# A change to a kernel

A Trainium2 kernel in raw Bass. Each change is traced through the code before it is run; then its result is given, and at the end why.

## The inputs

From the reference program:

~~~python
D_MODEL = 1024
BATCH = 1
SEQ = 256
DEPTH = 1
ATT_HEADS = 8
HEAD_DIM = 64
ATT_WIDTH = ATT_HEADS * HEAD_DIM
CONV_GROUPS = 8
CONV_WIDTH = D_MODEL - ATT_WIDTH
CONV_K = 3
FFN_CONV_K = 3
D_FF = 2816
Q_BLOCK = 128
RMS_EPS = 1e-6
IN_COLS = 3 * ATT_WIDTH + 3 * CONV_WIDTH + 2 * D_MODEL
IN_SPLITS = (ATT_WIDTH, 2 * ATT_WIDTH, 3 * ATT_WIDTH,
             3 * ATT_WIDTH + CONV_WIDTH, 3 * ATT_WIDTH + 2 * CONV_WIDTH,
             3 * ATT_WIDTH + 3 * CONV_WIDTH, 3 * ATT_WIDTH + 3 * CONV_WIDTH + D_MODEL)
GDN_HEADS = 8
GDN_DK = 128
GDN_DV = 128
GDN_CONV = 4
GDN_CHUNK = 64
FOX_HEADS = 8
FOX_DH = 128
FOX_BLOCK = 128
D_FF_2 = 4 * D_MODEL
EPS = 1e-6
GDN_QK_W = GDN_HEADS * GDN_DK
GDN_V_W = GDN_HEADS * GDN_DV
FOX_W = FOX_HEADS * FOX_DH
IN_SPLITS_2 = (GDN_QK_W, GDN_QK_W, GDN_V_W, GDN_V_W, GDN_HEADS, GDN_HEADS,
             FOX_W, FOX_W, FOX_W, FOX_HEADS, D_MODEL, D_MODEL)
N_IN = sum(IN_SPLITS_2)
_drawn_inputs = setup_inputs
def setup_inputs(seed=0):
    out = dict(first_inputs(seed))
    for name, value in second_inputs(seed + 1).items():
        if name != "x":
            out[name + "_2"] = value
    return out
def setup_inputs(seed=0):
    import zlib
    import numpy as np
    out = dict(_drawn_inputs(seed))
    spreads = {}
    factors = {'norm_mix_g_2': 7.848,
     'gdn_norm_g_2': 8.0,
     'fox_q_norm_g_2': 21.394,
     'fox_k_norm_g_2': 8.0,
     'norm_mlp_g_2': 16.811}
    for name, (base, spread) in spreads.items():
        noise = np.random.default_rng([zlib.crc32(name.encode()), seed]).standard_normal(out[name].shape)
        drawn = base * np.exp(spread * noise) if base else spread * noise
        out[name] = __import__('jax').numpy.asarray(drawn.astype(out[name].dtype))
    for name, factor in factors.items():
        out[name] = (out[name] * factor).astype(out[name].dtype)
    return out
~~~

## The kernel

This version passes the check below. Parts that the changes do not touch are left out, as marked.

~~~python
from contextlib import ExitStack
import concourse.bass as bass
from concourse import mybir
F32 = mybir.dt.float32
F32R = mybir.dt.float32r
ALU = mybir.AluOpType
ACT = mybir.ActivationFunctionType
AX = mybir.AxisListType.X
P = 128
T = 256
D = 1024
DC = D // P
NH = 8
# ... lines 14 to 17 left out
NEG = -1e30
KB = 1024
NRAW = 3
NW = 3
AHEAD = 2
MAIN = 3
class Queue:
    def __init__(self, sem, in_turn=False):
# ... lines 26 to 32 stand in the diff
                continue
            sem, v = t
            if self.seen.get(sem.name, 0) < v:
                self.seen[sem.name] = v
                self.prog.append(lambda e, s=sem, v=v: e.wait_ge(s, v))
    def do(self, fn, *toks, sig=True):
        self.wait(toks)
        if self.in_turn and self.n:
            self.wait([self.now()])
        if not sig:
            self.prog.append(fn)
            return None
        self.n += 1
        self.prog.append(lambda e, s=self.sem: fn(e).then_inc(s, 1))
        return (self.sem, self.n)
# ... lines 48 to 52 left out
def two_blocks(nc, x, norm_mix_pre, w_in, conv_mix_w, w_att_branch, w_conv_branch, w_out, norm_mix_post,
# ... lines 54 to 57 left out
    with ctx:
        base = 16640
# ... lines 60 to 71 left out
        RAW = [fixed(f"raw{i}", [P, 8, 256]) for i in range(NRAW)]
        WH = [fixed(f"wh{i}", [P, 8, 256], F32R) for i in range(NW)]
        WL = [fixed(f"wl{i}", [P, 8, 256], F32R) for i in range(NW)]
        XH = fixed("xh", [P, 8, T], F32R)
        XL = fixed("xl", [P, 8, T], F32R)
        XRES = fixed("xres", [P, 2, D])
        XS = fixed("xs", [P, 2, D])
        FG = fixed("fg", [P, 2, D])
        GP = fixed("gp", [P, D])
        ident = fixed("ident", [P, P])
        ones = fixed("ones", [P, P])
        TRI = fixed("tri", [P, P])
# ... lines 84 to 91 left out
        COLS = fixed("cols", [P, 276])
        ss = fixed("ss", [P, 4])
        rs = fixed("rs", [P, 4])
        npow = fixed("npow", [P, 16])
# ... lines 96 to 98 left out
        DEC = fixed("dec", [P, 4, 8])
        CG = {"mix": 0, "ffn": 8, "mix2": 16, "mlp2": 24, "cmix": 32, "gn": 44, "fq": 45, "fk": 46,
              "cfa": 47, "cfg": 113, "gdn": 179}
        R0 = off["p"]
        assert base + R0 + 80 * KB <= nc.sbuf_usable_end, (base + R0 + 80 * KB, nc.sbuf_usable_end)
        def reg(name, shape, kb, dt=F32):
            return at(name, shape, R0 + kb * KB, dt)
# ... lines 106 to 112 stand in the diff
        def tr(o, i, *toks, sig=False):
            return pe.do(lambda e: e.transpose(o, i, ident[:]), *toks, sig=sig)
        def afn(o, i, f, *toks, **kw):
            return act.do(lambda e: e.activation(o, i, f, **kw), *toks)
        def tt(q, o, a, b, op, *toks):
            return q.do(lambda e: e.tensor_tensor(o, a, b, op), *toks)
        def ts(q, o, a, s1, s2, op0, op1, *toks):
            if op1 is None:
                return q.do(lambda e: e.tensor_scalar(o, a, s1, None, op0), *toks)
            return q.do(lambda e: e.tensor_scalar(o, a, s1, s2, op0, op1), *toks)
        def stt(o, a, s, b, op0, op1, *toks):
            return dve.do(lambda e: e.scalar_tensor_tensor(o, a, s, b, op0, op1), *toks)
# ... lines 125 to 128 left out
        n_dma = [0]
        def load(q, dst, src):
            s = sem(f"ld{n_dma[0]}")
            n_dma[0] += 1
            q.prog.append(lambda e: e.dma_start(dst, src).then_inc(s, 16))
# ... lines 134 to 143 stand in the diff
        chunks = "a (c p) -> (a c) p"
        row(R1[0:8, :], norm_mix_pre.rearrange(chunks, p=P))
        row(R1[8:16, :], norm_ffn_pre.rearrange(chunks, p=P))
        row(R1[16:24, :], norm_mix_g_2.rearrange(chunks, p=P))
        row(R1[24:32, :], norm_mlp_g_2.rearrange(chunks, p=P))
        row(R1[32:44, :], conv_mix_w[0].rearrange(chunks, p=P))
        row(R1[44:45, :], gdn_norm_g_2)
        row(R1[45:46, :], fox_q_norm_g_2)
        row(R1[46:47, :], fox_k_norm_g_2)
        for k in range(3):
            row(R2[22 * k:22 * k + 22, :], conv_ffn_w[0, k:k + 1, 0:DFF1].rearrange(chunks, p=P))
            row(R3[22 * k:22 * k + 22, :], conv_ffn_w[0, k:k + 1, DFF1:2 * DFF1].rearrange(chunks, p=P))
        row(R4[0:96, :], gdn_conv_w_2[0].rearrange(chunks, p=P))
        hb_in = [load(act, hb[:, i, :], v[0].partition_broadcast(P))
                 for i, v in enumerate((gdn_dt_bias_2, gdn_a_log_2, fox_f_bias_2))]
        def setm(ap, v, *toks):
            return pool.do(lambda e: e.memset(ap, v), *toks)
        def sel(ap, cmp, fill, base_, pattern, cm, *toks):
            return pool.do(lambda e: e.affine_select(out=ap, in_=ap, compare_op=cmp, fill=fill, base=base_,
                                                     pattern=pattern, channel_multiplier=cm), *toks)
        k = setm(ident[:], 0.0)
        c_id = sel(ident[:], ALU.not_equal, 1.0, 0, [[-1, P]], 1, k)
        c_np = setm(npow[:], -0.5)
        c_on = setm(ones[:], 1.0)
        k = setm(TRI[:], 1.0)
        c_tri = sel(TRI[:], ALU.is_ge, 0.0, 0, [[-1, P]], 1, k)
        late = []
        def late_constants():
            k = setm(UF[:], 1.0)
            late.append(sel(UF[:], ALU.is_ge, 0.0, 0, [[1, P]], -1, k))
            for m, cmp, b_, st, cm in ((UI, ALU.is_ge, 0, 1, -1), (USM, ALU.is_gt, 0, 1, -1), (UL, ALU.is_gt, 0, -1, 1)):
# ... lines 175 to 178 left out
                else:
                    late.append(setm(m[64:128, 0:64], 0.0, k))
            k = setm(ONEB[:], 0.0)
            late.append(setm(ONEB[0:64, 0, :], 1.0, k))
            late.append(setm(ONEB[64:128, 1, :], 1.0, k))
            k = setm(MK3[:], 0.0)
            for b in (0, 256):
                late.append(sel(MK3[:, b:b + 128], ALU.is_ge, NEG, 0, [[-1, P]], 1, k))
            k = setm(ML[:], 0.0)
            for i, b in enumerate((2, 4, 8, 16, 32)):
                nb = P // (2 * b)
                v = ML[:, i, :].rearrange("p (n z b) -> p n z b", z=2, b=b)[:, :, 0, :]
                k2 = setm(v, -1.0, k)
                k2 = sel(v, ALU.is_ge, 0.0, -b, [[-2 * b, nb], [0, b]], 1, k2)
                late.append(sel(v, ALU.is_ge, 0.0, 2 * b - 1, [[2 * b, nb], [0, b]], -1, k2))
            k = setm(M1T[:], 0.0)
            v = M1T[:].rearrange("p (n z) -> p n z", z=2)[:, :, 1]
            late.append(sel(v, ALU.not_equal, -1.0, 0, [[-2, 64]], 1, k))
        raw_sem = [sem(f"rw{i}") for i in range(NRAW)]
        raw_cnt = [0] * NRAW
        raw_free = [[] for _ in range(NRAW)]
        w_free = [[] for _ in range(NW)]
# ... lines 201 to 207 stand in the diff
            sp.wait(raw_free[s])
            raw_cnt[s] += 16
            dst, src = RAW[s][:, 0:u["kc"], :], u["src"]
            sp.prog.append(lambda e: e.dma_start(dst, src).then_inc(raw_sem[s], 16))
            u["raw"] = (raw_sem[s], raw_cnt[s])
        def do_prep(i):
            u = units[i]
            s, w, kc = i % NRAW, i % NW, u["kc"]
            u["ready"] = []
            half = (kc + 1) // 2
            for a, b in ((0, half), (half, kc)):
                h = afn(WH[w][:, a:b, :], RAW[s][:, a:b, :], ACT.Copy, u["raw"], w_free[w])
# ... lines 220 to 235 stand in the diff
        def run_units():
            for i, u in enumerate(units):
                while state["load"] < min(len(units), i + AHEAD + NRAW):
                    if state["load"] - state["prep"] >= NRAW:
                        break
                    do_load(state["load"])
                    state["load"] += 1
                while state["prep"] < min(len(units), i + AHEAD + 1):
# ... lines 244 to 251 left out
                if u["before"]:
                    u["before"]()
                w, kc, k0 = i % NW, u["kc"], u["k0"]
                bk = state["bank"] % MAIN
                if u["first"]:
                    pe.wait(bank_free[bk])
                whole = u["first"] and u["last"]
                tok = None
# ... lines 260 to 267 stand in the diff
                            wh, wl = wh[:, c * P:(c + 1) * P], wl[:, c * P:(c + 1) * P]
                            trio = ((wh, xh), (wh, xl), (wl, xh))
                        else:
                            xh, xl = xh[:, c * P:(c + 1) * P], xl[:, c * P:(c + 1) * P]
                            trio = ((xh, wh), (xh, wl), (xl, wh))
                        for j, (l, r) in enumerate(trio):
# ... lines 274 to 310 stand in the diff
        def split(hi, lo, src, toks, free=(), q=None):
# ... lines 312 to 317 stand in the diff
            return xt_tok[q]
        qT = reg("qT", [P, 4, T], 0)
        kT = reg("kT", [P, 4, T], 4)
        vS = reg("vS", [P, 2, 512], 8)
        ccs = [reg(f"ccs{i}", [P, 2, T], 12 + 2 * i) for i in range(2)]
        pp = reg("pp", [P, 2, T], 16)
        cvy = reg("cvy", [P, 2, T], 18)
        att = [[reg(f"at{n}{i}", [P, 384], 25 + 1.5 * (2 * n + i)) for i in range(2)] for n in range(4)]
        ycH = reg("ycH", [P, 4, T], 37, F32R)
        ycL = reg("ycL", [P, 4, T], 41, F32R)
        oH = reg("oH", [P, 4, T], 45, F32R)
        oL = reg("oL", [P, 4, T], 49, F32R)
        sga = reg("sga", [P, 8, T], 53)
# ... lines 331 to 356 stand in the diff
                                                  ACT.Copy, scale=scale), t)
                tk[key, i] = k
                return [k]
            return evac
        for i in range(2):
            unit(w_cols(w, 0, 8, A0 + 256 * i), 8, "B", XH, XL, xt_of, keep(qT, "q", i, 0.125))
        for i in range(2):
            unit(w_cols(w, 0, 8, A1 + 256 * i), 8, "B", XH, XL, xt_of, keep(kT, "k", i))
        for i in range(2):
            def v_evac(ps, t, i=i):
                k = afn(vS[:, :, 256 * i:256 * i + 256], ps[:].rearrange("p (a n) -> p a n", a=2), ACT.Copy, t)
                tk["v", i] = k
                return [k]
            unit(w_cols(w, 0, 8, A2 + 256 * i), 8, "A", XH, XL, xt_of, v_evac)
        def cc_evac(ps, t):
            k = afn(ccs[0][:].rearrange("p c t -> p (c t)"), ps[:], ACT.Copy, t, tk.get("pp"))
            tk["cc"] = k
            return [k]
        def cx_evac(i):
            def evac(ps, t):
                c0 = CG["cmix"]
# ... lines 378 to 466 stand in the diff
            unit(w_cols(w, 0, 8, C2 + 256 * i), 8, "B", XH, XL, xt_of, cx_evac(i))
            unit(w_cols(w, 0, 8, C0 + 256 * i), 8, "B", XH, XL, xt_of, cb_evac(i))
        def gate_evac(dst, key, i, f=ACT.Sigmoid):
            def evac(ps, t):
                k = afn(dst, ps[:].rearrange("p (c t) -> p c t", c=2), f, t, tk.get(("free", key, i)))
                tk[key, i] = k
# ... lines 473 to 479 stand in the diff
                       sgc[i % 2][:].rearrange("p c t -> p (c t)"), ALU.mult, t, tk["gc", i])
                tk["free", "gc", i + 2] = k
                tk["mc", i] = k
                return [k]
# ... lines 484 to 495 stand in the diff
                sl = slice(2 * i, 2 * i + 2)
                m = mt[i % 2]
                if i == 0:
# ... lines 499 to 515 stand in the diff
            def evac(ps, t):
                qs = []
                for a in range(2):
                    qs.append(afn(FG[:, a, 256 * i:256 * i + 256], ps[:, a * 256:(a + 1) * 256], ACT.Square, t,
                                  tk.get("fg_free"), accum_out=gv_[:, 11, a, i:i + 1]))
                g = GP[:, 256 * i:256 * i + 256]
                k = tt(dve, FG[:, :, 256 * i:256 * i + 256], ps[:].rearrange("p (a n) -> p a n", a=2), mid(g, 2), ALU.mult,
                       qs, tk[gtok])
                tk[key, i] = [qs, k]
                return [k]
            return evac
        def post_norm(key):
            al = [tk[key, i] for i in range(4)]
            r = [dve.do(lambda e, a=a: e.tensor_reduce(ss[:, a:a + 1], gv_[:, 11, a, 0:4], AX, ALU.add), al)
                 for a in range(2)]
            k = ts(pool, rs[:, 0:2], ss[:, 0:2], 1.0 / D, 1e-6, ALU.mult, ALU.add, r)
            k = tt(pool, rs[:, 2:4], rs[:, 0:2], npow[:, 0:2], ALU.pow, k)
            return [stt(XRES[:, a, :], FG[:, a, :], rs[:, 2 + a:3 + a], XRES[:, a, :], ALU.mult, ALU.add, k, al)
                    for a in range(2)]
        tk["g_post"] = load(sp, GP[:], norm_mix_post[0].partition_broadcast(P))
        for i in range(4):
            unit(w_cols(w_out[0], 0, 8, 256 * i), 8, "A", XH, XL, m_of, post_evac(i, "po", "g_post"))
        fH = reg("fH", [P, FC1, T], 0, F32R)
        fL = reg("fL", [P, FC1, T], 22, F32R)
        ya = [reg(f"ya{i}", [P, 2, T], 44 + 2 * i) for i in range(2)]
        yg = [reg(f"yg{i}", [P, 2, T], 48 + 2 * i) for i in range(2)]
        f_tok = [None] * FC2
        def second_norm():
# ... lines 544 to 547 left out
            sp.wait(k)
# ... lines 549 to 552 left out
        def conv_evac(dst, cbase, nch, taps, c0, key, fin):
            def evac(ps, t):
                ys = []
                for j in range(2):
                    def wc(n, c=c0 + j):
                        return COLS[:, cbase + nch * n + c:cbase + nch * n + c + 1]
                    ys.append(afn(dst[:, j, :], ps[:, j * 256:(j + 1) * 256], ACT.Identity, t, tk.get(("free", key)),
                                  tk.get("ffn_f"), scale=wc(taps - 1)))
                done = []
                for j in range(2):
                    def wc(n, c=c0 + j):
                        return COLS[:, cbase + nch * n + c:cbase + nch * n + c + 1]
                    y = ys
                    for d in range(1, taps):
                        y = stt(dst[:, j, d:T], ps[:, j * 256:j * 256 + T - d], wc(taps - 1 - d), dst[:, j, d:T], ALU.mult,
                                ALU.add, y)
                    done.append(y)
                fin(done)
                return [y]
            return evac
        for i in range(FC1 // 2):
            def fin_a(done, i=i):
# ... lines 575 to 586 stand in the diff
            unit(w_cols(w_up[0], 0, 8, DFF1 + 256 * i), 8, "B", XH, XL, xt_of,
                 (lambda ps, t, i=i, f=fin_g: conv_evac(yg[i % 2], CG["cfg"], FC1, 3, 2 * i, ("x", i), f)(ps, [t, tk.get(("free", "yg", i))])))
        def f_of(q):
            return f_tok[q]
        for i in range(4):
            for n, (r0, kc) in enumerate(((0, 8), (8, 8), (16, 6))):
                unit(w_cols(w_down[0], r0 * P, kc, 256 * i), kc, "A", fH, fL, f_of, post_evac(i, "po2", "g_post2"),
                     k0=r0, first=n == 0, last_=n == 2)
# ... lines 595 to 599 left out
        fv = reg("fv", [P, 2, D], 40)
# ... lines 601 to 620 left out
        def third_norm():
# ... lines 622 to 626 left out
            sp.wait(tk["b2"])
# ... lines 628 to 632 left out
        def softplus(dst, src, tmp, toks, sign=1.0):
# ... lines 634 to 638 left out
        def small_side():
            b = 3
            ps = PS[b]
            pe.wait(bank_free[b])
# ... lines 643 to 686 left out
            pe.wait([g, late, bank_free[b]])
            for a in range(2):
                mm(ps5[:, 8 * a:8 * a + 8], UI[:], G_g[:, a, :], True, True, loose=True)
                mm(ps5[:, 16 + 8 * a:24 + 8 * a], UL[:], G_g[:, a, :], True, True, loose=True)
                for c in range(2):
                    n = 2 * a + c
                    t = mm(ps5[:, 32 + 8 * n:40 + 8 * n], ONEB[:, c, :], G_g[:, a, :], True, True,
                           sig=a == 1 and c == 1, loose=True)
            v2 = "p (a h) -> p a h"
            k = dve.do(lambda e: e.tensor_copy(G_G, ps5[:, 0:16].rearrange(v2, a=2)), t, g)
            k0 = afn(G_eG, G_G, ACT.Exp, k)
            k1 = afn(G_dec, ps5[:, 16:32].rearrange(v2, a=2), ACT.Exp, k)
            k2 = afn(DEC[:], ps5[:, 32:64].rearrange("p (a h) -> p a h", a=4), ACT.Exp, k, tk["b2"])
# ... lines 700 to 720 left out
        def head_sq(src, i, key, toks):
# ... lines 722 to 724 left out
            pe.wait(bank_free[b])
# ... lines 726 to 747 left out
        def bcast(col2, bank, toks, colof=None):
# ... lines 749 to 776 left out
        def fox_attention():
            st = {}
            def scores(h):
                b = 3 + h % 2
                S = PS[b]
                i = h % 2
                cr = tt(pool, CR[i][:], CX[:], HM[:, h:h + 1].broadcast_to([64, T]), ALU.mult, tk["CX"], tk["HM"],
                        st.get(("s", h - 2)))
                pe.wait([tk["fq", h], tk["fk", h], bank_free[b], tk["CL"]])
                mm(S[:, 0:128], fq[:, h, 0:128], fk[:, h, 0:128], True, False, loose=True)
                mm(S[:, 0:128], CL[:, 0:128], CR[i][:, 0:128], False, True, cr, loose=True)
                mm(S[:, 128:384], fq[:, h, 128:256], fk[:, h, :], True, False, loose=True)
                t = mm(S[:, 128:384], CL[:, 128:256], CR[i][:], False, True, sig=True, loose=True)
                st["s", h] = t
                s = sS[i]
                k = tt(dve, s[:], S[:, 0:384], MK3[:], ALU.add, t, st.get(("p", h - 2)))
                bank_free[b] = [k]
                m0 = stt2[:, 6, 2 * i:2 * i + 2]
                l0 = stt2[:, 7, 2 * i:2 * i + 2]
                ks = []
                for n, (u, v) in enumerate(((0, 128), (128, 384))):
                    r = dve.do(lambda e, n=n, u=u, v=v: e.tensor_reduce(m0[:, n:n + 1], s[:, u:v], AX, ALU.max, negate=True), k,
                               st.get(("n", h - 2)))
                    ks.append(afn(s[:, u:v], s[:, u:v], ACT.Exp, r, bias=m0[:, n:n + 1], accum_out=l0[:, n:n + 1]))
                r = dve.do(lambda e: e.reciprocal(l0, l0), ks)
                ns = [ts(dve, s[:, u:v], s[:, u:v], l0[:, n:n + 1], None, ALU.mult, None, r)
                      for n, (u, v) in enumerate(((0, 128), (128, 384)))]
                st["n", h] = ns
# ... lines 805 to 813 left out
            def values(h):
                i, b = h % 2, 6
                O = PS[b]
                mm(O[:, 0:256], fv[:, 0, h * P:(h + 1) * P], sT[i][:, 0:256], True, False, st["t", h], tk["fv", h // 2],
                   bank_free[b], loose=True)
                t = mm(O[:, 128:256], fv[:, 1, h * P:(h + 1) * P], sT[i][:, 256:384], False, True, sig=True, loose=True)
                st["o", h] = t
                s = split(obH[:, h, :], obL[:, h, :], O[:, 0:256], [t], tk["b2"])
                bank_free[b] = s
                tk["ob", h] = s
# ... lines 824 to 921 left out
        def prologue(a, g, al, f0):
# ... lines 923 to 930 left out
            pe.wait([al[h, n] for h in hs for n in range(4)])
# ... lines 932 to 981 left out
        def scan():
# ... lines 983 to 988 left out
            for c in range(4):
# ... lines 990 to 992 left out
                for g in range(2):
                    hs = range(4 * g, 4 * g + 4)
# ... lines 995 to 999 left out
                    for j, h in enumerate(hs):
                        mm(PS[bQ][rows_, j * P:(j + 1) * P], qd[:, h, cols_], Scur[:, h, :], j == 0, False, bank_free[bQ],
                           loose=True)
# ... lines 1003 to 1011 left out
                for g in range(2):
                    hs = range(4 * g, 4 * g + 4)
                    hsl = slice(4 * g, 4 * g + 4)
                    bQ, bS = 5 + g, 3 + g
                    pe.wait([st["kv", g], tokP["att", a, g], tokP["kd", a, g]])
# ... lines 1017 to 1024 left out
                    for j, h in enumerate(hs):
                        t = mm(PS[bQ][rows_, j * P:(j + 1) * P], gq[rows_, h, cols_], VN[rows_, h, :], False, j == 3,
                               sig=j == 3, loose=True)
                    st["vn", g] = t
                    st["r", g] = t
                    k = afn(oSv[rows_, a, hsl, :], PS[bQ][rows_, :].rearrange("p (h d) -> p h d", h=4), ACT.Copy, t, ends)
# ... lines 1031 to 1033 left out
                yield
# ... lines 1035 to 1037 left out
            ks = []
            for a in range(2):
                for h in range(NH):
                    ks.append(afn(jk[:, h, :], oSv[:, a, h, :], ACT.Square, alls, st.get(("sn", 0)), st.get(("sn", 1)),
                                  ks[-1:], accum_out=os_[:, a, h:h + 1]))
            k = ts(pool, os_, os_, 1.0 / 128, 1e-6, ALU.mult, ALU.add, ks)
            k = tt(pool, gv_[:, 8, :, :], os_, npow[:].rearrange("p (a h) -> p a h", a=2), ALU.pow, k)
            yield
# ... lines 1046 to 1052 stand in the diff
                    for a in range(2):
                        h = 2 * i + j
                        t = tr(PS[b][:, j * 256 + a * P:j * 256 + (a + 1) * P], oSv[:, a, h, :], sc, bank_free[b],
                               sig=j == 1 and a == 1)
                tmp = VN[:].rearrange("p h d -> p (h d)")[:, (i % 2) * 512:(i % 2) * 512 + 512]
                zz = gz[:, 2 * i:2 * i + 2, :].rearrange("p c t -> p (c t)")
                k = stt(tmp, PS[b][:], COLS[:, CG["gn"]:CG["gn"] + 1], zz, ALU.mult, ALU.mult, t, tk["gz", i],
                        st.get(("oa", i - 2)), st["vn", 0], st["vn", 1])
                bank_free[b] = [k]
                s = split(XH[:, 2 * i:2 * i + 2, :].rearrange("p c t -> p (c t)"),
                          XL[:, 2 * i:2 * i + 2, :].rearrange("p c t -> p (c t)"), tmp, [k], [tk["xt2"]])
                st["oa", i] = s
                tk["oa", 2 * i] = tk["oa", 2 * i + 1] = s
                if i % 2:
                    yield
        def ob_of(q):
            return tk["ob", q]
        def yb_evac(i):
            def evac(ps, t):
# ... lines 1072 to 1077 left out
        def start_gdn():
            drain()
# ... lines 1080 to 1088 left out
        for i in range(4):
            unit(w_cols(w2, 0, 8, GTB + 256 * i), 8, "B", XH, XL, xt_of, gate_evac(sgb[i % 2][:], "gb", i),
                 before=start_gdn if i == 0 else None)
# ... lines 1092 to 1103 left out
        def end_gdn():
            tk["xt2"] = pe.now()
            drain()
            tk["gdn_end"] = fence()
        def ya_evac(i):
            def evac(ps, t):
                sl = slice(2 * i, 2 * i + 2)
# ... lines 1111 to 1113 left out
                k2 = tt(pool, v, v, mbv[:, sl, :], ALU.add, k, tk["mb", i])
# ... lines 1115 to 1118 left out
        for i in range(4):
            unit(w_cols(w_proj_gdn_2[0], 0, 8, 256 * i), 8, "B", XH, XL, oa_of, ya_evac(i),
                 before=end_gdn if i == 0 else None)
# ... lines 1122 to 1124 left out
        def wo2_evac(i):
            def evac(ps, t):
                v = XRES[:, :, 256 * i:256 * i + 256]
                k = tt(dve, v, v, ps[:].rearrange("p (a n) -> p a n", a=2), ALU.add, t)
                res[i] = k
                return [k]
            return evac
        for i in range(4):
            unit(w_cols(w_out_2[0], 0, 8, 256 * i), 8, "A", mH, mL, m2_of, wo2_evac(i))
        f2H = reg("f2H", [P, FC2, T], 0, F32R)
        f2L = reg("f2L", [P, FC2, T], 32, F32R)
        rr = [reg(f"rr{i}", [P, 2, T], 64 + 2 * i) for i in range(3)]
        f2_tok = [None] * FC2
        def fourth_norm():
            xt_read["t"] = [pe.now()]
            xs_free["t"] = [tk["m2"], pool.now()]
            xr = [res[i] for i in range(4)]
            norm_to_xt(CG["mlp2"], [xr, xr])
            tk["f2"] = fence()
        def up2_evac(i):
            def evac(ps, t):
                r = rr[i % 3]
# ... lines 1147 to 1156 stand in the diff
            unit(w_cols(w_up_2[0], 0, 8, 256 * i), 8, "B", XH, XL, xt_of, up2_evac(i),
                 before=fourth_norm if i == 0 else None)
        def f2_of(q):
            return f2_tok[q]
        outs = []
        ov = out[0].rearrange("(a p) n -> p a n", p=P)
        s_out = sem("s_out")
        def fin_evac(i):
            def evac(ps, t):
                v = XRES[:, :, 256 * i:256 * i + 256]
                k = tt(dve, v, v, ps[:].rearrange("p (a n) -> p a n", a=2), ALU.add, t)
                outs.append((i, k))
                return [k]
            return evac
        for i in range(4):
            for n in range(4):
                unit(w_cols(w_down_2[0], n * 8 * P, 8, 256 * i), 8, "A", f2H, f2L, f2_of, fin_evac(i), k0=8 * n,
                     first=n == 0, last_=n == 3)
        run_units()
        for i, k in outs:
            sp.wait([k])
            sp.prog.append(lambda e, i=i: e.dma_start(ov[:, :, 256 * i:256 * i + 256],
                                                      XRES[:, :, 256 * i:256 * i + 256]).then_inc(s_out, 16))
        sp.prog.append(lambda e: e.wait_ge(s_out, 64))
# ... lines 1181 to 1190 left out
def kernel(**inputs):
# ... lines 1192 to 1196 left out
    for name in _INS:
        a = _np.ascontiguousarray(inputs[name])
        arrays[f"in_{name}"] = a
        args.append(nc.dram_tensor(f"in_{name}", a.shape, mybir.dt.from_np(a.dtype), kind="ExternalInput").ap())
    args.append(nc.dram_tensor("out_0", (1, T, D), F32, kind="ExternalOutput").ap())
# ... lines 1202 to 1204 left out
~~~

## The check

Each version is built for the chip and then run in the instruction-level simulator with its race detector on. The run must end, and the outputs must be finite and agree with the reference within bounds. A version can fail by a data race, a semaphore race, a deadlock, NaN or inf, wrong values, a read of memory that it has not written, or a refusal by the build. The simulator fills memory that was never written with NaN and refuses most reads of bytes that still belong to an earlier tile.

## Change 1, to the kernel above

~~~diff
--- before.py
+++ after.py
@@ -26,7 +26,7 @@
         self.sem, self.n, self.seen, self.prog, self.in_turn = sem, 0, {}, [], in_turn
     def wait(self, toks):
         for t in toks:
-            if t is None:
+            if not t:
                 continue
             if isinstance(t, list) or not isinstance(t[1], int):
                 self.wait(t)
@@ -106,7 +106,32 @@
         PS = [ctx.enter_context(nc.psum_tensor(f"ps{i}", [P, 512], F32)) for i in range(8)]
         pe, act, dve, pool, sp = (Queue(sem(f"s_{n}"), n == "pool") for n in ("pe", "act", "dve", "pool", "sp"))
         engines = (pe, act, dve, pool)
+        later, side = [], []
+        def defer(n, fn):
+            later.append([n, fn])
+        def run_later():
+            for d in [d for d in later if d[0] <= 0]:
+                later.remove(d)
+                d[1]()
+        def flush():
+            while later:
+                m = min(d[0] for d in later)
+                for d in later:
+                    d[0] -= m
+                run_later()
+        def tick():
+            for d in later:
+                d[0] -= 1
+            run_later()
+            for g in list(side):
+                if next(g, "end") == "end":
+                    side.remove(g)
+        def drain():
+            while side:
+                tick()
+            flush()
         def fence():
+            flush()
             return [q.now() for q in engines]
         def mm(o, l, r, start, stop, *toks, sig=False, loose=False):
             return pe.do(lambda e: e.matmul(o, l, r, start=start, stop=stop, skip_group_check=loose), *toks, sig=sig)
@@ -134,10 +159,10 @@
             return (s, 16)
         xv = x[0].rearrange("(a p) n -> p a n", p=P)
         x_in = [load(sp, XRES[:, a, :], xv[:, a, :]) for a in range(2)]
-        R1 = reg("r1", [P, P], 0)
-        R2 = reg("r2", [P, P], 0.5)
-        R3 = reg("r3", [P, P], 1)
-        R4 = reg("r4", [P, P], 1.5)
+        R1 = reg("r1", [P, P], 76)
+        R2 = reg("r2", [P, P], 76.5)
+        R3 = reg("r3", [P, P], 77)
+        R4 = reg("r4", [P, P], 77.5)
         rows = []
         def row(dst, src):
             rows.append(load(act, dst, src))
@@ -201,7 +226,6 @@
         bank_free = {i: [] for i in range(8)}
         units = []
         state = {"load": 0, "prep": 0, "bank": 0}
-        side = []
         def do_load(i):
             u = units[i]
             s = i % NRAW
@@ -220,16 +244,6 @@
                 lo = tt(dve, WL[w][:, a:b, :], RAW[s][:, a:b, :], WH[w][:, a:b, :].bitcast(F32), ALU.subtract, h, w_free[w])
                 u["ready"] += [(h, lo)] * (b - a)
             raw_free[s] = [lo]
-        def tick():
-            while side:
-                try:
-                    next(side[0])
-                    return
-                except StopIteration:
-                    side.pop(0)
-        def drain():
-            while side:
-                tick()
         def unit(src, kc, mode, xh, xl, xtok, evac, k0=0, first=True, last_=True, before=None):
             units.append(dict(src=src, kc=kc, mode=mode, xh=xh, xl=xl, xtok=xtok, evac=evac, k0=k0, first=first,
                               last=last_, before=before))
@@ -260,8 +274,9 @@
                 for c in range(2):
                     o = PS[bk][:, c * 256:(c + 1) * 256]
                     for q in range(kc):
-                        xt = u["xtok"]
-                        pe.wait([u["ready"][q], xt(k0 + q) if callable(xt) else xt])
+                        while u["xtok"](k0 + q) is None:
+                            tick()
+                        pe.wait([u["ready"][q], u["xtok"](k0 + q)])
                         xh, xl = u["xh"][:, k0 + q, :], u["xl"][:, k0 + q, :]
                         wh, wl = WH[w][:, q, :], WL[w][:, q, :]
                         if u["mode"] == "B":
@@ -274,37 +289,38 @@
                             st = j == 0 and q == 0 and (u["first"] and (whole or c == 0))
                             end = j == 2 and q == kc - 1 and u["last"]
                             tok = mm(o, l, r, st, end, sig=(j == 2 and q == kc - 1), loose=not whole)
-                    tick()
+                        if q % 2:
+                            tick()
                 w_free[w] = [tok]
                 if u["last"]:
                     bank_free[bk] = u["evac"](PS[bk], tok)
                     state["bank"] += 1
         xt_tok = [None] * 8
         xt_read = {"t": []}
-        def norm_to_xt(gcol, xtoks):
+        def norm_to_xt(gcol, xtoks, gtok=()):
+            sc = [None, None]
             sq = [afn(XS[:, a, :], XRES[:, a, :], ACT.Square, xtoks[a], xs_free["t"], accum_out=ss[:, a:a + 1])
                   for a in range(2)]
-            k = ts(pool, rs[:, 0:2], ss[:, 0:2], 1.0 / D, 1e-6, ALU.mult, ALU.add, sq)
-            k = tt(pool, rs[:, 2:4], rs[:, 0:2], npow[:, 0:2], ALU.pow, k, c_np)
-            sc = [ts(dve, XS[:, a, :], XRES[:, a, :], rs[:, 2 + a:3 + a], None, ALU.mult, None, k, sq) for a in range(2)]
+            for a in range(2):
+                k = ts(pool, rs[:, a:a + 1], ss[:, a:a + 1], 1.0 / D, 1e-6, ALU.mult, ALU.add, sq[a])
+                k = tt(pool, rs[:, 2 + a:3 + a], rs[:, a:a + 1], npow[:, 0:1], ALU.pow, k, c_np)
+                sc[a] = ts(dve, XS[:, a, :], XRES[:, a, :], rs[:, 2 + a:3 + a], None, ALU.mult, None, k, sq[a])
             free = xt_read["t"]
+            turned = {}
+            for a in range(2):
+                for c in range(8):
+                    b, j = 3 + c // 2, c % 2
+                    t = tr(PS[b][:, j * 256 + a * P:j * 256 + (a + 1) * P], XS[:, a, c * P:(c + 1) * P],
+                           sc[a], c_id, bank_free[b], sig=a == 1)
+                    turned[c] = t
             for g in range(4):
                 b = 3 + g
-                for j in range(2):
-                    for a in range(2):
-                        c = 2 * g + j
-                        t = tr(PS[b][:, j * 256 + a * P:j * 256 + (a + 1) * P], XS[:, a, c * P:(c + 1) * P],
-                               sc[a], c_id, bank_free[b], sig=(j == 1 and a == 1))
-                hs = []
-                for j in range(2):
-                    c = 2 * g + j
-                    hs.append(afn(XH[:, c, :], PS[b][:, j * 256:(j + 1) * 256], ACT.Identity, t, free,
-                                  scale=COLS[:, gcol + c:gcol + c + 1]))
-                for j in range(2):
-                    c = 2 * g + j
-                    lo = stt(XL[:, c, :], PS[b][:, j * 256:(j + 1) * 256], COLS[:, gcol + c:gcol + c + 1],
+                hs = [afn(XH[:, c, :], PS[b][:, (c % 2) * 256:(c % 2 + 1) * 256], ACT.Identity, turned[2 * g + 1], free, gtok,
+                          scale=COLS[:, gcol + c:gcol + c + 1]) for c in (2 * g, 2 * g + 1)]
+                for c in (2 * g, 2 * g + 1):
+                    lo = stt(XL[:, c, :], PS[b][:, (c % 2) * 256:(c % 2 + 1) * 256], COLS[:, gcol + c:gcol + c + 1],
                              XH[:, c, :].bitcast(F32), ALU.mult, ALU.subtract, hs, free)
-                    xt_tok[c] = [hs[j], lo]
+                    xt_tok[c] = [hs[c % 2], lo]
                 bank_free[b] = [lo]
             xs_free["t"] = [t]
         xs_free = {"t": []}
@@ -312,6 +328,9 @@
             h = afn(hi, src, ACT.Copy, list(toks), list(free))
             l = tt(q or dve, lo, src, hi.bitcast(F32), ALU.subtract, h, list(free))
             return [h, l]
+        def split_later(hi, lo, src, toks, free, got):
+            h = afn(hi, src, ACT.Copy, list(toks), list(free))
+            defer(2, lambda: got([h, tt(dve, lo, src, hi.bitcast(F32), ALU.subtract, h, list(free))]))
         def w_cols(w, r0, kc, c0, n=256):
             return w[r0:r0 + kc * P, c0:c0 + n].rearrange("(k p) n -> p k n", p=P)
         def xt_of(q):
@@ -331,26 +350,30 @@
         sgc = [reg(f"sgc{i}", [P, 2, T], 61 + 2 * i) for i in range(2)]
         mcv = reg("mcv", [P, 8, T], 65)
         mt = [reg(f"mt{i}", [P, 2, T], 73 + 2 * i) for i in range(2)]
+        def gains():
+            t = pe.do(lambda e: e.transpose(PS[7][:, 0:8], R1[0:8, :], ident[0:8, 0:8]), rows[0], c_id)
+            k = dve.do(lambda e: e.tensor_copy(COLS[:, 0:8], PS[7][:, 0:8]), t)
+            bank_free[7] = [k]
+            return k
         def head_rows():
-            t = None
+            yield
+            t = bank_free[7]
             for src, n, c in ((R1, 47, 0), (R2, 66, 47), (R3, 66, 113), (R4, 96, 179)):
                 t = pe.do(lambda e, src=src, n=n, c=c: e.transpose(PS[7][:, c:c + n], src[0:n, :], ident[0:n, 0:n]),
-                          rows, c_id)
-                bank_free[7] = [t]
-            t = dve.do(lambda e: e.tensor_copy(COLS[:, 0:275], PS[7][:, 0:275]), t)
+                          rows, t)
+            yield
+            t = dve.do(lambda e: e.tensor_copy(COLS[:, 8:275], PS[7][:, 8:275]), t)
             bank_free[7] = [t]
-            return t
+            tk["cols"] = t
+        tk = {}
         act.prog.append(lambda e: e.preload_act_table_set("natural_log_exp_and_others"))
-        c_cols = head_rows()
-        act.wait([c_cols])
-        dve.wait([c_cols])
-        norm_to_xt(CG["mix"], x_in)
+        norm_to_xt(CG["mix"], x_in, gains())
+        side.append(head_rows())
         late_constants()
         w = w_in[0]
         A0, A1, A2 = 0, 512, 1024
         C0, C1, C2 = 1536, 2048, 2560
         GA, GC = 3072, 4096
-        tk = {}
         def keep(dst, key, i, scale=1.0):
             def evac(ps, t):
                 k = act.do(lambda e: e.activation(dst[:, 2 * i:2 * i + 2, :].rearrange("p c t -> p (c t)"), ps[:],
@@ -378,89 +401,88 @@
                 k = tt(dve, pp[:].rearrange("p c t -> p (c t)"), ps[:], ccs[0][:].rearrange("p c t -> p (c t)"),
                        ALU.mult, t, tk["cc"], tk.get("cvy"))
                 tk["pp"] = k
-                done = []
-                for j in range(2):
-                    c = 2 * i + j
-                    def wc(n):
-                        return COLS[:, c0 + 4 * n + c:c0 + 4 * n + c + 1]
-                    y = afn(cvy[:, j, :], pp[:, j, :], ACT.Identity, k, tk.get("yc"), scale=wc(2))
-                    y = stt(cvy[:, j, 1:T], pp[:, j, 0:T - 1], wc(1), cvy[:, j, 1:T], ALU.mult, ALU.add, y)
-                    y = stt(cvy[:, j, 2:T], pp[:, j, 0:T - 2], wc(0), cvy[:, j, 2:T], ALU.mult, ALU.add, y)
-                    done.append(y)
-                tk["cvy"] = done
+                def wc(j, n):
+                    c = c0 + 4 * n + 2 * i + j
+                    return COLS[:, c:c + 1]
+                ys = [afn(cvy[:, j, :], pp[:, j, :], ACT.Identity, k, tk.get("yc"), tk["cols"], scale=wc(j, 2))
+                      for j in range(2)]
+                def rest():
+                    tk["cvy"] = []
+                    for j in range(2):
+                        y = stt(cvy[:, j, 1:T], pp[:, j, 0:T - 1], wc(j, 1), cvy[:, j, 1:T], ALU.mult, ALU.add, ys[j])
+                        y = stt(cvy[:, j, 2:T], pp[:, j, 0:T - 2], wc(j, 0), cvy[:, j, 2:T], ALU.mult, ALU.add, y)
+                        tk["cvy"].append(y)
+                    tk["pp"] = y
+                defer(2, rest)
                 return [k]
             return evac
         def cb_evac(i):
             def evac(ps, t):
                 k = tt(dve, cvy[:].rearrange("p c t -> p (c t)"), ps[:], cvy[:].rearrange("p c t -> p (c t)"), ALU.mult,
                        t, tk["cvy"])
-                s = split(ycH[:, 2 * i:2 * i + 2, :], ycL[:, 2 * i:2 * i + 2, :], cvy[:], [k])
-                tk["yc"] = s
-                tk["ycT", 2 * i] = tk["ycT", 2 * i + 1] = s
-                return [k]
-            return evac
-        def attention():
-            zb, cb_, ob = (3, 4), (5, 6), 7
-            st = {}
+                def got(s):
+                    tk["yc"] = s
+                    tk["ycT", 2 * i] = tk["ycT", 2 * i + 1] = s
+                split_later(ycH[:, 2 * i:2 * i + 2, :], ycL[:, 2 * i:2 * i + 2, :], cvy[:], [k], (), got)
+                return [k]
+            return evac
+        def attention(e_):
+            zs, e, s_, d = (att[n][e_] for n in range(4))
+            bz, bc = 3 + 2 * e_, 4 + 2 * e_
+            z, C = PS[bz], PS[bc]
             def diag(ap):
                 return ap[:].rearrange("p (b t) -> p b t", b=3)[:, 0::2, :]
-            def scores(h):
-                c, o, z = h // 2, 64 * (h % 2), PS[zb[h % 2]]
-                zs, e, s_, d = (att[n][h % 2] for n in range(4))
+            k_o = None
+            for h in range(e_, NH, 2):
+                c, o = h // 2, 64 * e_
                 kk, qq = kT[o:o + 64, c, :], qT[o:o + 64, c, :]
-                mm(z[:, 0:256], kk[:, 0:P], qq, True, True, tk["q", c // 2], tk["k", c // 2], bank_free[zb[h % 2]])
+                while ("k", c // 2) not in tk:
+                    yield
+                mm(z[:, 0:256], kk[:, 0:P], qq, True, True, tk["q", c // 2], tk["k", c // 2], bank_free[bz])
                 t = mm(z[:, 256:384], kk[:, P:T], qq[:, P:T], True, True, sig=True)
-                prev = st.get(("w", h - 2), [])
-                z0 = afn(zs[:], z[:, 0:384], ACT.Copy, t, prev)
-                a = afn(e[:], zs[:], ACT.Abs, z0, st.get(("sp", h - 2), []))
+                yield
+                z0 = afn(zs[:], z[:, 0:384], ACT.Copy, t)
+                bank_free[bz] = [z0]
+                a = afn(e[:], zs[:], ACT.Abs, z0)
                 a = afn(e[:], e[:], ACT.Exp, a, scale=-1.0)
                 a = afn(e[:], e[:], ACT.Ln, a, bias=1.0)
-                k = stt(s_[:], zs[:], 0.0, e[:], ALU.max, ALU.add, a, z0, st.get(("c", h - 2), []))
-                st["sp", h] = [k]
+                yield
+                yield
+                k = stt(s_[:], zs[:], 0.0, e[:], ALU.max, ALU.add, a, z0)
                 v = diag(s_)
-                st["s", h] = pool.do(lambda en: en.affine_select(
+                ks = pool.do(lambda en: en.affine_select(
                     out=v, in_=v, compare_op=ALU.is_gt, fill=0.0, base=0, pattern=[[0, 2], [1, P]],
                     channel_multiplier=-1), k)
-                bank_free[zb[h % 2]] = [z0]
-                st["z0", h] = z0
-            def sums(h):
-                b = cb_[h % 2]
-                C = PS[b]
-                zs, e, s_, d = (att[n][h % 2] for n in range(4))
-                mm(C[:, 0:256], TRI[:], s_[:, 0:256], True, False, st["s", h], c_tri, bank_free[b], loose=True)
+                yield
+                yield
+                mm(C[:, 0:256], TRI[:], s_[:, 0:256], True, False, ks, c_tri, bank_free[bc], loose=True)
                 mm(C[:, 128:256], ones[:], s_[:, 256:384], False, True, c_on, loose=True)
                 t = mm(C[:, 256:384], TRI[:], s_[:, 256:384], True, True, sig=True, loose=True)
-                st["c", h] = [t]
-                k = tt(dve, d[:], zs[:], C[:, 0:384], ALU.subtract, t, st["z0", h], st.get(("o", h - 2), []))
-                bank_free[b] = [k]
-                v = diag(d)
-                st["w", h] = [k]
+                yield
+                k = tt(dve, d[:], zs[:], C[:, 0:384], ALU.subtract, t, z0, k_o)
+                bank_free[bc] = [k]
+                w_ = diag(d)
                 k = pool.do(lambda en: en.affine_select(
-                    out=v, in_=v, compare_op=ALU.is_gt, fill=NEG, base=0, pattern=[[0, 2], [1, P]],
+                    out=w_, in_=w_, compare_op=ALU.is_gt, fill=NEG, base=0, pattern=[[0, 2], [1, P]],
                     channel_multiplier=-1), k)
-                st["e", h] = afn(d[:], d[:], ACT.Exp, k)
-            def values(h):
-                c, o = h // 2, 64 * (h % 2)
-                d = att[3][h % 2]
-                O = PS[ob]
-                mm(O[o:o + 64, 0:256], vS[:, 0, h * 64:(h + 1) * 64], d[:, 0:256], True, False, st["e", h],
-                   tk["v", h // 4], bank_free[ob] if h % 2 == 0 else [], loose=True)
-                t = mm(O[o:o + 64, 128:256], vS[:, 1, h * 64:(h + 1) * 64], d[:, 256:384], False, True, sig=True, loose=True)
-                st["o", h] = [t]
-                if h % 2:
-                    s = split(oH[:, c, :], oL[:, c, :], O[:, 0:256], [t])
-                    bank_free[ob] = s
-                    tk["oT", c] = s
-            for n in range(NH + 2):
-                if n < NH:
-                    scores(n)
-                if 1 <= n <= NH:
-                    sums(n - 1)
-                if n >= 2:
-                    values(n - 2)
-                yield
+                yield
+                yield
+                k = afn(d[:], d[:], ACT.Exp, k)
+                yield
+                while ("v", h // 4) not in tk:
+                    yield
+                mm(z[o:o + 64, 0:256], vS[:, 0, h * 64:(h + 1) * 64], d[:, 0:256], True, False, k, tk["v", h // 4],
+                   bank_free[bz], loose=True)
+                k_o = mm(z[o:o + 64, 128:256], vS[:, 1, h * 64:(h + 1) * 64], d[:, 256:384], False, True, sig=True,
+                         loose=True)
+                yield
+                hh = afn(oH[o:o + 64, c, :], z[o:o + 64, 0:256], ACT.Copy, k_o)
+                yield
+                ll = tt(dve, oL[o:o + 64, c, :], z[o:o + 64, 0:256], oH[o:o + 64, c, :].bitcast(F32), ALU.subtract, hh)
+                bank_free[bz] = [hh, ll]
+                tk["oT", h] = [hh, ll]
         def start_attention():
-            side.append(attention())
+            side.extend(attention(e_) for e_ in range(2))
         for i in range(2):
             unit(w_cols(w, 0, 8, C1 + 256 * i), 8, "B", XH, XL, xt_of, cc_evac,
                  before=start_attention if i == 0 else None)
@@ -473,7 +495,7 @@
                 return [k]
             return evac
         def yc_of(q):
-            return tk["ycT", q]
+            return tk.get(("ycT", q))
         def ycv_evac(i):
             def evac(ps, t):
                 k = tt(dve, mcv[:, 2 * i:2 * i + 2, :].rearrange("p c t -> p (c t)"), ps[:],
@@ -484,12 +506,14 @@
             return evac
         for i in range(4):
             unit(w_cols(w, 0, 8, GC + 256 * i), 8, "B", XH, XL, xt_of, gate_evac(sgc[i % 2][:], "gc", i),
-                 before=drain if i == 0 else None)
+                 before=None)
             unit(w_cols(w_conv_branch[0], 0, 4, 256 * i), 4, "B", ycH, ycL, yc_of, ycv_evac(i))
         for i in range(4):
             unit(w_cols(w, 0, 8, GA + 256 * i), 8, "B", XH, XL, xt_of, gate_evac(sga[:, 2 * i:2 * i + 2, :], "ga", i))
         def o_of(q):
-            return tk["oT", q]
+            if ("oT", 2 * q) in tk and ("oT", 2 * q + 1) in tk:
+                return [tk["oT", 2 * q], tk["oT", 2 * q + 1]]
+            return None
         m_tok = [None] * 8
         def yat_evac(i):
             def evac(ps, t):
@@ -499,17 +523,19 @@
                     xt_read["t"] = [tk["xt_done"]]
                 k = tt(dve, m[:].rearrange("p c t -> p (c t)"), ps[:], sga[:, sl, :].rearrange("p c t -> p (c t)"),
                        ALU.mult, t, tk["ga", i], tk.get(("mt", i - 2)))
-                k2 = tt(pool, m[:], m[:], mcv[:, sl, :], ALU.add, k, tk["mc", i])
-                s = split(XH[:, sl, :], XL[:, sl, :], m[:], [k2], xt_read["t"])
-                tk["mt", i] = s
-                m_tok[2 * i] = m_tok[2 * i + 1] = s
-                return [k]
-            return evac
-        def mark_xt():
+                k2 = tt(dve, m[:], m[:], mcv[:, sl, :], ALU.add, k, tk["mc", i])
+                def got(s):
+                    tk["mt", i] = s
+                    m_tok[2 * i] = m_tok[2 * i + 1] = s
+                split_later(XH[:, sl, :], XL[:, sl, :], m[:], [k2], xt_read["t"], got)
+                return [k]
+            return evac
+        def y_att_start():
             tk["xt_done"] = pe.now()
+            drain()
         for i in range(4):
             unit(w_cols(w_att_branch[0], 0, 4, 256 * i), 4, "B", oH, oL, o_of, yat_evac(i),
-                 before=mark_xt if i == 0 else None)
+                 before=y_att_start if i == 0 else None)
         def m_of(q):
             return m_tok[q]
         def post_evac(i, key, gtok):
@@ -575,12 +601,16 @@
                 tk["ya", i] = done
             def fin_g(done, i=i):
                 s = i % 2
-                k = afn(yg[s][:], yg[s][:], ACT.Gelu_apprx_tanh, done)
-                k = tt(pool, ya[s][:], ya[s][:], yg[s][:], ALU.mult, k, tk["ya", i])
-                r = split(fH[:, 2 * i:2 * i + 2, :], fL[:, 2 * i:2 * i + 2, :], ya[s][:], [k], tk["ffn_f"])
-                tk["free", "ya", i + 2] = r
-                tk["free", "yg", i + 2] = k
-                f_tok[2 * i] = f_tok[2 * i + 1] = r
+                def got(r):
+                    tk["free", "ya", i + 2] = r
+                    f_tok[2 * i] = f_tok[2 * i + 1] = r
+                def product():
+                    k = afn(yg[s][:], yg[s][:], ACT.Gelu_apprx_tanh, done)
+                    k = tt(pool, ya[s][:], ya[s][:], yg[s][:], ALU.mult, k, tk["ya", i])
+                    tk["free", "yg", i + 2] = k
+                    defer(3, lambda: split_later(fH[:, 2 * i:2 * i + 2, :], fL[:, 2 * i:2 * i + 2, :], ya[s][:], [k],
+                                                 tk["ffn_f"], got))
+                defer(2, product)
             unit(w_cols(w_up[0], 0, 8, 256 * i), 8, "B", XH, XL, xt_of,
                  (lambda ps, t, i=i, f=fin_a: conv_evac(ya[i % 2], CG["cfa"], FC1, 3, 2 * i, ("x", i), f)(ps, [t, tk.get(("free", "ya", i))])),
                  before=second_norm if i == 0 else None)
@@ -1046,7 +1076,8 @@
             sc = []
             for a in range(2):
                 sc.append(tt(dve, oSv[:, a, :, :], oSv[:, a, :, :], last(gv_[:, 8, a, :], P), ALU.mult, k))
-            tk["o_sc"] = sc
+            while "xt2" not in tk:
+                yield
             for i in range(4):
                 b = 3 + i
                 for j in range(2):
@@ -1147,10 +1178,12 @@
                 k = afn(r[:].rearrange("p c t -> p (c t)"), ps[:], ACT.Relu, t, tk.get(("rr", i - 3)), tk["f2"])
                 k2 = afn(f2H[:, 2 * i:2 * i + 2, :], r[:], ACT.Square, k, tk["f2"])
                 k3 = tt(pool, r[:], r[:], r[:], ALU.mult, k2)
-                l = tt(dve, f2L[:, 2 * i:2 * i + 2, :], r[:], f2H[:, 2 * i:2 * i + 2, :].bitcast(F32), ALU.subtract, k2, k3,
-                       tk["f2"])
-                tk["rr", i] = l
-                f2_tok[2 * i] = f2_tok[2 * i + 1] = [k2, l]
+                def rest():
+                    l = tt(dve, f2L[:, 2 * i:2 * i + 2, :], r[:], f2H[:, 2 * i:2 * i + 2, :].bitcast(F32), ALU.subtract,
+                           k2, k3, tk["f2"])
+                    tk["rr", i] = l
+                    f2_tok[2 * i] = f2_tok[2 * i + 1] = [k2, l]
+                defer(4, rest)
                 return [k]
             return evac
         for i in range(FC2 // 2):
~~~

### Trace

1. Hunks in order.
- `wait`: skips any falsy token.
- Scheduler: `later`, `defer`, `flush`; `tick` steps every side generator; `fence` flushes.
- R1..R4 move from 0..2 KiB to 76..78 KiB.
- Old `side` and `tick` removed; the unit loop ticks at odd q and while `xtok` is None.
- `norm_to_xt`: per-half statistics, transposes a-major into banks 3-6, new `gtok`.
- `split_later`; `gains`/`head_rows` on bank 7 and COLS; `act.wait([c_cols])` and `dve.wait([c_cols])` removed.
- `cx_evac`, `cb_evac`: deferred tails on pp, cvy, ycH, ycL.
- `attention(e_)`: two generators, banks 3/4 and 5/6, keys `("oT", h)`.
- `yc_of`, `o_of` may return None; `yat_evac` adds on DVE; the drain moves to `y_att_start`.
- `fin_g`, `up2_evac` defer work; the scan waits for `"xt2"`.

2. Falsy tokens. `gtok=()` would have reached `t[1]`; `if not t` skips it. A real token is a non-empty tuple, so no wait is lost.

3. Can the new order deadlock? Every wait still names a token produced earlier in Python emission order, so engine waits form no cycle. A build-time loop could spin in `drain` if the scan waited for xt2 there. `end_gdn` sets `tk["xt2"] = pe.now()` before its `drain()`, and the drains in `y_att_start` and `start_gdn` come before the scan is needed. The body of `start_gdn` is left out.

4. R1..R4. mt[1] covers 75..77 KiB, so R1 and R2 lie under it. R readers are PE transposes in the first unit's ticks. mt[1] is first written in `yat_evac(1)` by DVE after PE token `t`, far later on PE; the Trainium skill states that matmuls (a transpose being one) complete in program order. qT at 0..4 KiB no longer shares bytes with the rows, as needed now that `head_rows` runs during the q unit. 78 KiB is inside the asserted 80.

5. COLS. `gains` waits `rows[0]`, which loads exactly R1[0:8], transposes to PS[7][:,0:8] and copies to COLS[:,0:8]. `hs` waits `gtok`; the `stt` waits `hs`, so DVE is covered through ACT. `head_rows`: tick 1 yields, tick 2 transposes after `bank_free[7]` (the copy), tick 3 copies 8:275 and sets `tk["cols"]`. Source widths 47, 66, 66, 96 end at 275. Who reads columns 8+ with the removed waits gone? First `cx_evac`, with `tk["cols"]` on ACT; its `stt` waits `ys`. Later ACT and DVE readers follow those in queue order after the waits. `tk["cols"]` exists by the first unit, as kc=8 gives 4 ticks per c, 8 per unit.

6. `norm_to_xt`. For c=0 the a=0 transpose waits sc[0], the a=1 one sc[1] and signals. `turned[2g+1]` is the last write to bank 3+g, since both a=0 writes and c=2g's a=1 write precede it on PE. ACT then reads bank 3 while PE is on bank 4: distinct banks. `lo` waits both `hs`, so the two readers are serial. `xs_free` takes c=7, a=1, a signalling one. Pool works on rs columns a and 2+a after `sq[a]`; npow is [P,1], matching. Nothing is left unwaited.

7. Conv tail. The i=0 `cx_evac` defers 2; the cb unit brings 8 ticks, so `tk["cvy"]` exists when `cb_evac` reads it. The i=1 pp write waits `tk["cvy"]`, both final `stt`s, and those waited the ACT reads. cvy's next ACT write waits `"yc"`, set two ticks after cb, before the next cc unit ends. `rest` captures i and `ys` per evac.

8. Attention, e_=0: h=0,2,4,6. q, k and v tokens exist, since `start_attention` precedes C1. Trip h=0: scores in bank 3, ACT copy z0, Abs/Exp/Ln, DVE s_, Pool select, sums in bank 4, DVE d, Pool, Exp, values into bank 3 after `bank_free[bz]=[z0]`, then hh and ll. Trip h=2: z0 overwrites zs with no explicit prior wait. Is zs still being read? Scores of h=2 wait [hh, ll]; hh waits k_o, which waits Exp, Pool and the DVE subtract that read zs. Closed through `t`. The same chain covers e and s_; d waits k_o. Last trip h=6 behaves alike. e_=1 uses banks 5 and 6 with partitions 64..127, and `oH[o:o+64]` matches the output partitions. Values: start=True over 0:256, then accumulation on 128:256 where bits are set. No other group enters that bank between, because no `yield` stands between the two matmuls.

9. `o_of` returns both heads' tokens for chunk q. `yat_evac`: m is rewritten at i+2 after `tk["mt", i]`; the deferred split runs within 2 ticks and each kc=4 unit ticks 4 times. XH is overwritten after xt_done, taken after the last GA unit; the drained attention does not read XH.

10. FFN. product after 2 ticks, split after 3 more, subtract after 2 more: 7. ya[i+2] is evacuated two units on, more than 8 ticks, so `("free","ya",i+2)` is present; yg likewise. The i=10 tail falls in the first w_down unit; chunks 20 and 21 are read in the third. `second_norm` and other fences flush first. `up2_evac`: 4 ticks against reuse three units later; f2_tok None makes the loop tick.

11. GDN stage. Side generators there now advance together and more often, where before only `side[0]` did. The list appended in `start_gdn` is left out, so cross-generator ordering cannot be confirmed. What is printed: the second-phase XH writes wait `[tk["xt2"]]` and now cannot be emitted before it exists; fox scores, values and scan take `bank_free` tokens. `tk["o_sc"]` has no printed reader.

12. Weighing. No printed line shows an unordered access, missing token or illegal operand. The riskiest new access is zs overwritten by the next head's z0, closed by `bank_free[bz] = [hh, ll]` before the scores. The main residual risk is the unseen GDN generators running side by side. The forecast is a pass.

Verdict before the run: it passes the check (chance of passing: 77 in 100).

### Result

The version passed the check.

## Why change 1 passed

A near version failed with a data race:

~~~text
PsumBankConflict: PSUM bank conflict (core 0): Activation READ(ps3) and the earlier PE WRITE(ps3) both use PSUM bank 3, partitions 0-31, and nothing orders them: the earlier instruction is PE instruction #11 and engine Activation is only synchronized with PE instructions through #10.
Prior Instruction I-4216 :  PE Matmult out=[dt.float32@ps3_set+384:[[512, 128], [1, 128]]] in=[dt.float32@ident_64_set:[[128, 128], [1, 128]], dt.float32@xs_61_set+1152:[[2048, 128], [1, 128]]] start_tensor_calc=True stop_tensor_calc=True is_transpose=True tile_size=(128, 128) tile_position=(0, 0)  update:S[s_pe]++1
[cut]
~~~

From that version to this one:

~~~diff
--- before.py
+++ after.py
@@ -316,9 +316,9 @@
             for g in range(4):
                 b = 3 + g
-                hs = [afn(XH[:, c, :], PS[b][:, (c % 2) * 256:(c % 2 + 1) * 256], ACT.Identity, turned[c], free, gtok,
+                hs = [afn(XH[:, c, :], PS[b][:, (c % 2) * 256:(c % 2 + 1) * 256], ACT.Identity, turned[2 * g + 1], free, gtok,
                           scale=COLS[:, gcol + c:gcol + c + 1]) for c in (2 * g, 2 * g + 1)]
                 for c in (2 * g, 2 * g + 1):
                     lo = stt(XL[:, c, :], PS[b][:, (c % 2) * 256:(c % 2 + 1) * 256], COLS[:, gcol + c:gcol + c + 1],
-                             XH[:, c, :].bitcast(F32), ALU.mult, ALU.subtract, hs[c % 2], free)
+                             XH[:, c, :].bitcast(F32), ALU.mult, ALU.subtract, hs, free)
                     xt_tok[c] = [hs[c % 2], lo]
                 bank_free[b] = [lo]
~~~

The near version broke at the read-out in `norm_to_xt`. The transposes now run with all eight `a=0` writes first, then the `a=1` writes, and only the latter signal. Each of banks 3 to 6 holds two chunks, so bank 3 is finished only by chunk 1 with `a=1`.

Both ACT reads of a bank wait for `turned[2 * g + 1]`, that last write. TensorE completes its matmuls in order, as the Trainium skill states, so this token covers the bank's other three writes. The kernel before the change had the same cover: it signalled at `j == 1 and a == 1`, once per bank.

The near version waited for `turned[c]`. For chunk 0 that is PE instruction #10: one transpose in `gains`, eight for `a=0`, then chunk 0 with `a=1`. The message names #11, writing `ps3_set+384` from `xs_61_set+1152`, which is chunk 1 with `a=1`. The columns differ, but the message and the skill both judge by bank and partitions.

The second edited line makes `lo` wait on all of `hs`. With `hs[c % 2]`, the first DVE read of a bank could meet ACT's second read of it, which the skill counts as a collision. The printed part of the message does not name that pair, and no run with it as the only fault is shown.

On a chip. No chip run of this version is shown, and a pass in the simulator leaves that open.

The trace in hindsight. The forecast was right, and step 6 decided it: it found `turned[2g+1]` to be the last write to bank 3+g and saw that `lo` waits on both `hs`, which are the two lines the near version lacked.

Step 10 is false in "ya[i+2] is evacuated two units on": after the `yg` unit of i come `ya` i+1, `yg` i+1 and `ya` i+2, so it is the third unit, after 24 ticks against the 7 needed.

Its "`second_norm` and other fences flush first" rests partly on left-out lines, as does step 11 on the GDN generators. The pass settles that doubt for the simulator's schedule. Step 4 leaves out one reader of the rows: `gains` transposes `R1[0:8, :]` before the first unit, which is earlier still than the reads it names.

To carry over. When writes into a shared PSUM bank are reordered, check that every reader on another engine waits for the last write to the bank in the 32-partition quadrants it reads, not only to its own columns, unless the later writes wait for that reader, and that readers on two engines in one bank and quadrant are ordered with each other.
